# A change to a kernel

A Trainium2 kernel in raw Bass. Each change is traced through the code before it is run; then its result is given, and at the end why.

## The inputs

From the reference program:

~~~python
D_MODEL = 2048
BATCH = 1
SEQ = 256
DEPTH = 1
MIX_WIDTH = D_MODEL
HEAD_DIM = 128
SB_HEADS = 8
SB_WIDTH = SB_HEADS * HEAD_DIM
SB_BLOCK = 128
GLA_HEADS = 4
GLA_HEAD_V = HEAD_DIM
GLA_HEAD_K = HEAD_DIM // 2
GLA_WIDTH = GLA_HEADS * GLA_HEAD_V
GLA_KEY_WIDTH = GLA_HEADS * GLA_HEAD_K
GLA_GATE_RANK = 16
GLA_GATE_TAU = 16.0
GLA_CHUNK = 64
SGU_GROUPS = 4
SGU_WIDTH = MIX_WIDTH - SB_WIDTH - GLA_WIDTH
SGU_GROUP_DIM = SGU_WIDTH // SGU_GROUPS
SGU_CHUNK = 128
N_MIX_HEADS = MIX_WIDTH // HEAD_DIM
N_MEM = 256
XA_HEADS = 4
XA_HEAD_DIM = 128
XA_WIDTH = XA_HEADS * XA_HEAD_DIM
EPS = 1e-6
IN_SPLITS = [SB_WIDTH, SB_WIDTH, SB_WIDTH, SB_WIDTH,
             GLA_KEY_WIDTH, GLA_KEY_WIDTH, GLA_WIDTH, GLA_GATE_RANK, GLA_WIDTH,
             SGU_WIDTH, SGU_WIDTH, SGU_WIDTH]
IN_WIDTH = sum(IN_SPLITS)
IN_OFFSETS = [int(o) for o in np.cumsum(IN_SPLITS)[:-1]]
DEPTH_2 = 2
CHUNK = 64
N_A_LAYERS = DEPTH_2 // 2
N_B_LAYERS = DEPTH_2 - N_A_LAYERS
RWKV_HEAD = 64
def setup_inputs(seed=0):
    out = dict(first_inputs(seed))
    for name, value in second_inputs(seed + 1).items():
        if name != "x":
            out[name + "_2"] = value
    return out
def setup_inputs(seed=0):
    import zlib
    import numpy as np
    out = dict(_drawn_inputs(seed))
    spreads = {}
    factors = {'b_gla_gate': 3.434,
     'sgu_norm': 8.0,
     'b_sgu': 2.91,
     'out_norm': 3.677,
     'norm_xattn': 8.0,
     'norm_mem': 8.0,
     'final_norm_2': 21.704,
     'rwkv_w1_2': 4.114,
     'rwkv_w2_2': 4.175,
     'rwkv_a0_2': 2.694,
     'rwkv_k_k_2': 18.804,
     'rwkv_k_a_2': 4.657,
     'rwkv_lnx_w_2': 4.996,
     'rwkv_lnx_b_2': 4.99,
     'kv_norm_2': 16.824,
     'b_f_2': 4.356,
     'ffn_norm_2': 2.698}
    for name, (base, spread) in spreads.items():
        noise = np.random.default_rng([zlib.crc32(name.encode()), seed]).standard_normal(out[name].shape)
        drawn = base * np.exp(spread * noise) if base else spread * noise
        out[name] = __import__('jax').numpy.asarray(drawn.astype(out[name].dtype))
    for name, factor in factors.items():
        out[name] = (out[name] * factor).astype(out[name].dtype)
    return out
~~~

## The kernel

This version passes the check below. Parts that the changes do not touch are left out, as marked.

~~~python
from contextlib import ExitStack
import concourse.bass as bass
from concourse import mybir
F32 = mybir.dt.float32
F32R = mybir.dt.float32r
U8 = mybir.dt.uint8
ACT = mybir.ActivationFunctionType
ALU = mybir.AluOpType
AXX = mybir.AxisListType.X
P = 128
D = 2048
KT = D // P
S = 256
# ... lines 14 to 35 left out
def two_block_kernel(nc, a, out, stop=6):
# ... lines 37 to 43 left out
    with ExitStack() as ctx:
# ... lines 45 to 47 left out
        def at(name, tiles_at, shape, dt=F32):
            return nc.alloc_sbuf_tensor_at(name, shape, dt, offset=BASE + tiles_at * TILE)
        X = at("x_resid", 0, [P, KT, S])
        raw = [at(f"w_raw{i}", 16 + 4 * i, [P, HALF, P]) for i in range(4)]
        wh = [at(f"w_high{i}", 32 + 4 * i, [P, HALF, P], F32R) for i in range(4)]
        wl = [at(f"w_low{i}", 48 + 4 * i, [P, HALF, P], F32R) for i in range(4)]
        AHL, BHL = at("a_pair", 64, [P, 2, KT, S], F32R), at("b_pair", 96, [P, 2, KT, S], F32R)
        AH, AL, BH, BL = AHL[:, 0], AHL[:, 1], BHL[:, 0], BHL[:, 1]
        AF, BF = at("a_scratch", 64, [P, 32, S]), at("b_scratch", 96, [P, 32, S])
        G = at("g", 128, [P, 64, S])
        CHL = at("c_pair", 144, [P, 2, KT, S], F32R)
        CH, CL = CHL[:, 0], CHL[:, 1]
        UPH, UPL = at("first_high", 132, [P, 2, S], F32R), at("first_low", 134, [P, 2, S], F32R)
        FORGET, PICK = at("forget_pair", 189, [P, S], F32R), at("forget_pick", 190, [P, 2, P], F32R)
        LH, LL = at("lora_high", 184, [P, 4, S], F32R), at("lora_low", 188, [P, 4, S], F32R)
# ... lines 63 to 86 left out
        def sem(name):
            if name not in names:
                names[name] = ctx.enter_context(nc.semaphore(name))
            return names[name]
# ... lines 91 to 232 left out
        def both_halves(dve, dst, bank, parts=P):
# ... lines 234 to 494 left out
                        o = dve.scalar_tensor_tensor(out=b["S"][:, S * t:S * t + FW[t]], in0=q[s][:, S * t:S * t + FW[t]],
                                                     scalar=row, in1=cm[:, S - FW[t]:S], op0=ALU.add, op1=ALU.add)
# ... lines 497 to 501 left out
                        o = dve.tensor_reduce(stat[:, s, t:t + 1], b["S"][:, S * t:S * t + FW[t]], AXX, ALU.max, negate=True)
# ... lines 503 to 532 left out
        onehot, headrec = at("head_pick", 148, [P, 8, P], F32R), at("head_rows", 192, [P, S], F32R)
# ... lines 534 to 1642 left out
        def rw_layout():
            left = [[G, 0, 56], [AF, 0, 32]]
            def take(cnt, form=None):
                for piece in left:
# ... lines 1647 to 1655 left out
            for s in range(2):
# ... lines 1657 to 1664 left out
                d = {key: [take(2) for _ in range(2)] for key in ("at", "rt")}
# ... lines 1666 to 1669 left out
                d.update((key, take(1)) for key in ("bt", "kt", "v"))
# ... lines 1671 to 1677 left out
        RW_T, RW_C, RW_S = rw_layout()
        chunks = lambda t: t.rearrange("p (c n) -> p c n", n=P)
        rng = lambda h: slice(64 * h, 64 * h + 64)
# ... lines 1681 to 1717 left out
        def rw_pool(pool):
# ... lines 1719 to 1725 left out
            def load_values(j):
                for s in range(2):
                    if j:
                        pool.wait_ge(sem("rw_part"), part(j - 1, s, "tok"))
# ... lines 1730 to 1732 left out
                    pool.dma_start(RW_S[s]["v"], spill_ap[2, 2 * j + s]).then_inc(sem(f"rw_v{s}"), 16)
# ... lines 1734 to 1750 left out
                    pool.wait_ge(sem("rw_taken"), part(i, s, key))
# ... lines 1752 to 1770 left out
            def decayed(j):
                for s in range(2):
                    t, d = RW_T[s], RW_S[s]
                    pool.wait_ge(sem("rw_kk"), pv(j, s))
                    pool.tensor_tensor(t["av"], t["kk"], t["av"], ALU.mult).then_inc(sem("rw_ab"), 1)
                for s in range(2):
                    t, d = RW_T[s], RW_S[s]
                    pool.wait_ge(sem("rw_ab"), pv(j, s))
                    pool.wait_ge(sem("rw_exp"), pv(j, s))
                    pool.tensor_tensor(d["bt"], t["av"], t["ex"], ALU.mult).then_inc(sem("rw_bt"), 1)
                for s in range(2):
                    t, d = RW_T[s], RW_S[s]
# ... lines 1783 to 1825 left out
        def rw_scalar(act):
# ... lines 1827 to 1849 left out
            def decays(j, s):
                t, s1 = RW_T[s], RW_S[s]["s1"][j % 2]
# ... lines 1852 to 1858 left out
            def taken(i, key):
                for s in range(2):
                    act.wait_ge(sem("rw_part"), part(i, s, key))
                    act.activation(RW_C[s][key], bank4(3 * s + 2), ACT.Copy).then_inc(sem("rw_taken"), 1)
# ... lines 1863 to 1945 left out
                        act.activation(RW_C[s]["xsa"][:, 0:P], q[3 * s + 2][:, 320 * c:320 * c + P], ACT.Copy).then_inc(sem("rw_xc"), 1)
                    for s in range(2):
                        act.wait_ge(sem("rw_sa"), 4 * i + 2 * c + s + 1)
                        act.activation(RW_C[s]["xsa"][:, P:S], q[3 * s + 2][:, P - P * c:S - P * c], ACT.Copy).then_inc(sem("rw_sac"), 1)
                    if c == 0:
                        if i < LAST:
                            for s in range(2):
                                lower(j, s)
                        if i:
                            split_high(act, UP0 + fin + 4)
                        if i > 1:
                            high(i - 2)
            outputs(LAST)
            high(LAST - 1)
            spread_logs(LAST)
            spreads(LAST)
            high(LAST)
            split_high(act, UP0 + LAST + 4)
        def rw_tensor(pe):
            quads = lambda bank: q[bank][:, :].rearrange("p (h c n) -> p h c n", h=2, c=2)
            def up(j):
                slot = (UP0 + j) % 4
                flat = lambda w: w.rearrange("p k n -> p (k n)")
                high, low = (flat(wh[slot][:, :, :]), flat(wl[slot][:, :, :])) if j else (flat(UPH[:, :, :]), flat(UPL[:, :, :]))
                if j:
                    pe.wait_ge(sem("w_lo"), UP0 + j + 1)
                else:
                    pe.wait_ge(*after("first_lo"))
                for s in range(2):
                    if j:
                        pe.wait_ge(sem("rw_sig"), pv(j - 1, s))
                    if j == 1:
                        pe.wait_ge(sem("rw_bon"), pv(0, s))
                    for x in range(2):
                        o, c = q[3 * s + 2][:, S * x:S * x + S], slice(256 * x + P * s, 256 * x + P * s + P)
                        pe.matmul(o, high[0:96, c], LH[0:96, x, :], start=True, stop=False)
                        pe.matmul(o, high[0:96, c], LL[0:96, x, :], start=False, stop=False)
                        mm = pe.matmul(o, low[0:96, c], LH[0:96, x, :], start=False, stop=True)
                    mm.then_inc(sem("rw_up"), 1)
            def gate(j, s):
                slot = (UP0 + j) % 4
                flat = lambda w: w[slot][:, :, :].rearrange("p k n -> p (k n)")
                if j == 0:
                    pe.wait_ge(sem("w_lo"), UP0 + 1)
                pe.wait_ge(sem("rw_sd"), logged(j, s))
                o = q[3 * s][:, 0:S]
                for k in range(2):
                    c = slice(512 + 256 * k + P * s, 512 + 256 * k + P * s + P)
                    pe.matmul(o, flat(wh)[:, c], LH[:, 2 + k, :], start=k == 0, stop=False)
                    pe.matmul(o, flat(wh)[:, c], LL[:, 2 + k, :], start=False, stop=False)
                    mm = pe.matmul(o, flat(wl)[:, c], LH[:, 2 + k, :], start=False, stop=k == 1)
                mm.then_inc(sem("w_used" if s else "rw_gp"), 1)
            def squares(j):
                for s in range(2):
                    pe.wait_ge(sem("rw_sq"), pv(j, s))
                    if j > 1:
                        pe.wait_ge(sem("rw_ysq"), pv(j - 2, s))
                    pe.matmul(early(j, s)[0], bones[:], RW_T[s]["sq"], start=True, stop=True).then_inc(sem("rw_ss"), 1)
            def bonus(j):
                for s in range(2):
                    pe.wait_ge(sem("rw_rk"), pv(j, s))
                    pe.wait_ge(sem("rw_nrm"), logged(j, s))
                    pe.matmul(early(j, s)[1], bones[:], RW_T[s]["t"], start=True, stop=True).then_inc(sem("rw_bs"), 1)
            def spreads(i):
                for s in range(2):
                    pe.wait_ge(sem("rw_ysq"), pv(i, s))
                    pe.wait_ge(sem("rw_cp"), pv(min(i + 1, LAST), s))
                    pe.matmul(q[3 * s][:, S:2 * S], bones[:], RW_C[s]["ysq"], start=True, stop=True).then_inc(sem("rw_var"), 1)
            def systems(j, s):
                d = RW_S[s]
                pe.wait_ge(sem("rw_at"), pv(j, s))
                pe.wait_ge(sem("rw_bt"), pv(j, s))
                at = d["at"][j % 2]
                for h in range(2):
                    for c in range(2):
                        pe.matmul(quads(3 * s)[:, h, c, :], at[:, h, P * c:P * c + P], d["bt"][:, P * c:P * c + P], start=True, stop=True)
                for h in range(2):
                    for c in range(2):
                        for b in range(4):
                            r = slice(P * c + 32 * b, P * c + 32 * b + 32)
# ... lines 2026 to 2033 stand in the diff
                            pe.wait_ge(sem("rw_sig"), pv(i + 1, s))
# ... lines 2035 to 2044 stand in the diff
                    pe.wait_ge(sem("rw_taken"), part(i, s, "RK"))
                    pe.wait_ge(sem(f"rw_v{s}"), 16 * i + 16)
                    for x, src in enumerate((d["bt"][:, 0:P], d["kt"][:, 0:P])):
                        pe.transpose(q[3 * s + 2][:, P * x:P * x + P], src, ident[:])
                    if i == 0 and s == 0:
                        pe.wait_ge(*after("rw_ctr"))
                    for x in range(2):
                        mm = pe.matmul(q[3 * s + 2][:, P * (2 + x):P * (3 + x)], d["v"][:, P * x:P * x + P], kge[:], start=True, stop=True)
                    mm.then_inc(sem("rw_part"), 1)
            def last_rows(i):
                for s in range(2):
                    b = RW_C[s]
                    pe.wait_ge(sem("rw_sac"), 4 * i + 2 + s + 1)
                    for h in range(2):
                        mm = pe.matmul(ps[s][rng(h), P:S], b["xsa"][:, P + 64 * h:P + 64 * h + 64], b["RB"][:, 2 * h + 1, :],
                                       start=False, stop=True)
                    mm.then_inc(sem("rw_y"), 1)
            def inputs(i, only):
                for s in only:
                    b = RW_C[s]
                    pe.wait_ge(sem("rw_masked"), part(i, s, "AK", 6))
                    pe.wait_ge(sem("rw_taken"), part(i, s, "tok"))
                    for h in range(2):
                        mm = pe.matmul(q[3 * s + 2][:, 64 * h:64 * h + 64], b["AK"][:, 2 * h, :], b["tok"][:, 2, rng(h)], start=True, stop=True)
                    mm.then_inc(sem("rw_x"), 1)
            def joint(i):
                par = i % 2
                pe.wait_ge(sem("rw_u"), u_done(i, 0, 5))
                if i < LAST:
                    systems(i + 1, 0)
                pe.wait_ge(sem("rw_u"), u_done(i, 1, 5))
                for s in range(2):
                    b = RW_C[s]
                    pe.wait_ge(sem("rw_xc"), 4 * i + s + 1)
                    for h in range(2):
                        mm = pe.matmul(q[3 * s + 2][:, P + 64 * h:P + 64 * h + 64], b["U"][:, 2 * h, :], b["xsa"][:, rng(h)],
                                       start=True, stop=True)
                    mm.then_inc(sem("rw_sa"), 1)
                if i < LAST:
                    systems(i + 1, 1)
                for s in range(2):
                    b = RW_C[s]
                    pe.wait_ge(sem("rw_sac"), 4 * i + s + 1)
                    for h in range(2):
                        o, sa = q[3 * s + 2][rng(h), 256:320], b["xsa"][:, P + 64 * h:P + 64 * h + 64]
                        pe.matmul(o, b["tok"][:, 0, rng(h)], sa, start=True, stop=False)
                        mm = pe.matmul(o, b["tok"][:, 1, rng(h)], b["tok"][:, 2, rng(h)], start=False, stop=True)
                    mm.then_inc(sem("rw_s1"), 1)
                for s in range(2):
                    b = RW_C[s]
                    pe.wait_ge(sem("rw_masked"), part(i, s, "RK", 6))
                    if i < LAST:
                        pe.wait_ge(sem("rw_bon"), pv(i + 1, s))
                    else:
                        pe.wait_ge(sem("rw_ysq"), pv(i - 1, s))
                    for h in range(2):
                        o = ps[s][rng(h), 0:P]
                        pe.matmul(o, b["xsa"][:, P + 64 * h:P + 64 * h + 64], b["RB"][:, 2 * h, :], start=True, stop=False)
                        pe.matmul(o, b["tok"][:, 2, rng(h)], b["RK"][:, 2 * h, :], start=False, stop=True)
                for s in range(2):
                    b = RW_C[s]
                    for h in range(2):
                        pe.matmul(ps[s][rng(h), P:S], b["tok"][:, 3, rng(h)], b["RK"][:, 2 * h + 1, :], start=True, stop=False)
                for s in range(2):
                    b, d = RW_C[s], RW_S[s]
                    pe.wait_ge(sem("rw_s1c"), pv(i, s))
                    for h in range(2):
                        o = q[3 * s + 2][:, 320 + 64 * h:384 + 64 * h]
                        pe.matmul(o, b["AK"][:, 2 * h + 1, :], b["tok"][:, 3, rng(h)], start=True, stop=False)
                        mm = pe.matmul(o, d["at"][par][:, h, P:S], d["s1"][par][:, 0:64], start=False, stop=True)
                    mm.then_inc(sem("rw_x"), 1)
                for s in range(2):
                    d = RW_S[s]
                    for h in range(2):
                        pe.matmul(ps[s][rng(h), P:S], d["s1"][par][:, 0:64], d["rt"][par][:, h, P:S], start=False, stop=False)
                for s in range(2):
                    b = RW_C[s]
                    pe.wait_ge(sem("rw_xc"), 4 * i + 2 + s + 1)
                    for h in range(2):
                        mm = pe.matmul(q[3 * s + 2][:, 64 * h:64 * h + 64], b["U"][:, 2 * h + 1, :], b["xsa"][:, rng(h)],
# ... lines 2125 to 2136 left out
            for i in range(8):
                j, fin, par = i + 1, i - 1, i % 2
                for lv in range(6):
# ... lines 2140 to 2164 left out
                    elif lv == 1:
# ... lines 2166 to 2169 left out
                        products(i, "kt", "at")
                    elif lv == 2:
                        products(i, "bt", "rt")
# ... lines 2173 to 2222 left out
        def rw_vector(dve):
            st = Steps(dve, "rw_dve")
            def cleared():
                dve.wait_ge(sem("lora_done"), 4)
                for s in range(2):
                    dve.memset(RW_C[s]["Md"], 0.0)
                    for par in range(2):
                        dve.memset(RW_S[s]["rt"][par], 0.0)
                        o = dve.memset(RW_S[s]["at"][par], 0.0)
# ... lines 2232 to 2277 left out
            def decayed(j, only=range(2)):
                for s in only:
                    t, d = RW_T[s], RW_S[s]
                    dve.wait_ge(sem("rw_exp"), pv(j, s))
                    dve.wait_ge(sem("rw_kk"), pv(j, s))
                    for h in range(2):
                        o = dve.scalar_tensor_tensor(out=d["at"][j % 2][rng(h), h, :], in0=t["kk"][rng(h), :], scalar=-1.0, in1=t["sg"][rng(h), :],
                                                     op0=ALU.mult, op1=ALU.mult)
                    o.then_inc(sem("rw_at"), 1)
            def read(j):
                for s in range(2):
                    t, d = RW_T[s], RW_S[s]
                    for h in range(2):
                        o = dve.tensor_tensor(d["rt"][j % 2][rng(h), h, :], t["in"][rng(h), 0, :], t["cm"][rng(h), :], ALU.mult)
# ... lines 2292 to 2298 left out
            def bonus(j):
                for s in range(2):
                    d = RW_S[s]
# ... lines 2302 to 2320 left out
            def gated(i, k):
                for s in range(2):
                    y, d = RW_C[s]["y"][i % 2], RW_S[s]
# ... lines 2324 to 2365 left out
            for i in range(8):
# ... lines 2367 to 2405 left out
                for s in range(2):
                    s1 = RW_S[s]["s1"][par]
# ... lines 2408 to 2744 left out
~~~

## The check

Each version is built for the chip and then run in the instruction-level simulator with its race detector on. The run must end, and the outputs must be finite and agree with the reference within bounds. A version can fail by a data race, a semaphore race, a deadlock, NaN or inf, wrong values, a read of memory that it has not written, or a refusal by the build. The simulator fills memory that was never written with NaN and refuses most reads of bytes that still belong to an earlier tile. The race detector takes semaphore waits and drains, with what follows from them, as order. Queue order serves between TensorE's matmuls and transposes, except in the row-tile case below; on another engine it does not order a compute instruction's write after an earlier compute instruction's read, whatever the distance. It also counts as data races, when nothing orders them, two engines on one PSUM bank and 32-partition quadrant, reads included; two matmuls from different row tiles of one tiling mode into one bank and quadrant; and two Pool instructions in which different Q7 cores both read or both write the same 16 partitions, the cores being counted from each operand's start partition. A wait on an engine's compute instruction covers its earlier compute instructions. Most reads of SBUF or PSUM bytes last written under another tensor's name are refused, padding included.

## Change 1, to the kernel above

~~~diff
--- before.py
+++ after.py
@@ -2026,8 +2026,8 @@
                             mm = pe.matmul(block_out(3 * s + 1, S)[blk(b), 2 * h + c, :], at[:, h, r], d["bt"][:, r], start=True, stop=True)
                 mm.then_inc(sem("rw_mn"), 1)
             def products(i, left, right):
-                for s in range(2):
-                    d = RW_S[s]
+                nth = 3 * i + (0 if right == "at" else 1 if left == "bt" else 2)
+                for s in range(2):
                     pe.wait_ge(sem("rw_kt"), pv(i, s))
                     if right == "at":
                         if i < LAST:
@@ -2035,10 +2035,19 @@
                     else:
                         pe.wait_ge(sem("rw_rt"), pv(i, s))
                         pe.wait_ge(sem("rw_taken"), part(i, s, "AK" if left == "bt" else "RB"))
+                for crossed in range(2):
+                    if crossed:
+                        pe.wait_ge(sem("rw_first_heads"), nth + 1)
                     for c in range(2):
-                        mm = pe.matmul(quads(3 * s + 2)[:, :, c, :], d[left][:, P * c:P * c + P], d[right][i % 2][:, :, P * c:P * c + P],
-                                       start=True, stop=True)
-                    mm.then_inc(sem("rw_part"), 1)
+                        for s in range(2):
+                            h = s ^ crossed
+                            d = RW_S[s]
+                            mm = pe.matmul(quads(3 * s + 2)[:, h, c, :], d[left][rng(h), P * c:P * c + P],
+                                           d[right][i % 2][rng(h), h, P * c:P * c + P], start=True, stop=True)
+                            if crossed and c:
+                                mm.then_inc(sem("rw_part"), 1)
+                    if not crossed:
+                        mm.then_inc(sem("rw_first_heads"), 1)
             def tokens(i):
                 for s in range(2):
                     d = RW_S[s]
~~~

### Trace

1. The diff, hunk by hunk.
 - Hunk 1 adds `nth = 3 * i + (0 | 1 | 2)` in `products` and drops `d = RW_S[s]` from the first loop, which now holds only waits on `rw_kt`, `rw_sig`, `rw_rt` and `rw_taken`.
 - Hunk 2 replaces one matmul per (s, c), which contracted 128 partitions and covered both heads, with one per (crossed, c, s). Each contracts `rng(h)`, 64 partitions, into `quads(3 * s + 2)[:, h, c, :]`, in banks 2 and 5.
 - Hunk 2 also adds the semaphore `rw_first_heads`, incremented and waited on by TensorE, and issues the two `rw_part` increments in the `crossed and c` trips.

2. Do the values survive the halved contraction? `cleared` zeroes `RW_S[s]["rt"][par]` and `["at"][par]`. The later writers `d["at"][j % 2][rng(h), h, :]` and `d["rt"][j % 2][rng(h), h, :]` fill only head h's partitions in head h's plane. The old product for head 0 summed partitions 0-63 of real data plus 64-127 against zeros. The new one sums 0-63 only, and head 1 sums 64-127 only. The result is the same, and fewer bytes are read than before.

3. Shapes and operands. `d[left][rng(h), P*c:P*c+P]` is [64, 128], `d[right][i % 2][rng(h), h, ...]` is [64, 128], and the output is [128, 128], 512 bytes per partition. Both inputs start at partition 0 or 64, which are legal row positions, and the output starts at partition 0. `quads` splits 512 columns as h, c, n, so (h, c) starts at column 256h + 128c. The four combinations 0, 128, 256, 384 fill the bank, as the old strided output did. `systems` already uses the same slice form for its output.

4. Is every (s, h, c) written exactly once? With crossed = 0, h = s: bank 2 takes head 0 and bank 5 takes head 1, for c = 0 and 1. With crossed = 1, h = 1 - s: bank 2 takes head 1 and bank 5 takes head 0. That is eight matmuls covering four regions in each bank. Every one has `start=True, stop=True`, so clearing the written bits of the bank leaves the finished data in place, as the Trainium skill's PSUM page states.

5. Row tiles inside one call. Head 0 uses partitions 0-63 and head 1 uses 64-127, so they are different row tiles of one mode. Two such writes to one bank and quadrant would be a collision. In the first phase the issue order is bank 2/tile 0, bank 5/tile 64, bank 2/tile 0, bank 5/tile 64. No bank sees two row tiles. In the second phase bank 2 sees only tile 64 and bank 5 only tile 0.

6. Does anything order the two phases? The first phase ends with c = 1, s = 1, whose `mm` carries `then_inc(sem("rw_first_heads"), 1)`. The second begins with `pe.wait_ge(sem("rw_first_heads"), nth + 1)`. The increment is on the bank 5 matmul from tile 64, so is bank 2's last write from tile 0 covered? The check says that a wait on an engine's compute instruction covers its earlier compute instructions, and the Trainium skill's TensorE page says that matmuls end in program order, concurrent tiles included. The increment sits on the matmul itself, not on a trailing nop. The crossing is ordered.

7. Counts of the new semaphore. At i = 0 the call ("kt", "at") has nth 0, wait 1, and is the first increment. ("bt", "rt") has nth 1, wait 2. The remaining left/right pair, whose call is in left-out lines, has nth 2, wait 3; it must wait for `part(i, s, "RB")` to be taken, so it cannot precede the second. At i = 3 the waits are 10, 11, 12, and at i = 7 they are 22, 23, 24. One increment per call keeps pace provided each pair is called once per i; the third call is unseen. Only TensorE increments it, and in order, so no other increment can satisfy the wait.

8. Row tiles between calls. A call ends with bank 2 written from tile 64, and the next starts there from tile 0. Before ("bt", "rt") stands `wait_ge(rw_taken, part(i, s, "AK"))` for both s. That comes from ScalarE's `taken`, which first waits for `rw_part` of the same key and s. The previous writes are therefore complete and read. The "RB" wait does the same before the third call.

9. Neighbours in the same banks. `up` contracts 96 rows, `tokens`, `inputs` and `joint` contract 128, and none is the 64-row mode. Before the "at" call for i < 7, `rw_sig` at pv(i + 1, s) gates the reuse of `up`'s result. After the third call, `tokens` waits for `rw_taken` of "RK". At i = 7 no `rw_sig` wait is made; the third call of i = 6, which wrote these banks from the other row tile, is ordered before this call by that `rw_taken` wait in `tokens`. The new code issues no matmul with fewer waits ahead of it than before.

10. Can ScalarE be early on bank 2 or 5? In the last phase c = 1, s = 0 increments `rw_part` first, then s = 1. The order s = 0 then s = 1 is unchanged, so the values `part(i, s, key)` stand. At s = 0's increment all four bank 2 regions are complete: two by the phase wait and two by order. Reading bank 2 while bank 5 is still written concerns different banks.

11. Do the gathered waits close a cycle? Waits for s = 1 now come before s = 0's matmuls. Does any depend on s = 0's new `rw_part`? `taken(i, key)` handles both s for one key before another key, so "AK" for s = 1 needs only the previous call. `rw_rt` comes from `read`, which loops over both s. The `rw_kt` and `rw_sig` producers are in left-out lines. The printed lines show no dependence of s = 1's operands on s = 0's product of the same call. The self-wait on `rw_first_heads` follows its own increment in the queue, so it can be satisfied.

12. Release of `bt`, `kt`, `at`, `rt`. An overwrite gated on `rw_part` for s sees all of that s's reads issued at or before the incrementing matmul, which completion order covers. The dropped `d` is not used in the wait lines and is set again inside the new loop before use.

13. Weighing. The riskiest access is bank 2's head 1 write from row tile 64 after its head 0 write from row tile 0, and it is closed by `pe.wait_ge(sem("rw_first_heads"), nth + 1)`. Between calls the `rw_taken` waits close it. Some doubt remains over the unseen third call and the unseen producers. The forecast is that the version passes.

Verdict before the run: it passes the check (chance of passing: 87 in 100).

### Result

The version passed the check. It also gave the right result on a Trainium2 chip.

## Why change 1 passed

A near version failed with a data race:

~~~text
PsumBankConflict: PSUM bank conflict (core 0): Activation READ(side2) and the earlier PE WRITE(side2) both use PSUM bank 4, partitions 0-31, and nothing orders them: the earlier instruction is PE instruction #5239 and engine Activation is only synchronized with PE instructions through #5238.
Prior Instruction I-16668 :  PE Matmult out=[dt.float32@side2_set+384:[[512, 128], [1, 128]]] in=[dt.float32@g_66_set+1053568:[[16384, 64], [1, 128]], dt.float32@g_66_set+1056896:[[16384, 64], [1, 128]]] start_tensor_calc=True stop_tensor_calc=True tile_size=(64, 128) tile_position=(64, 0)  update:S[rw_part]++1
[cut]
~~~

From that version to this one:

~~~diff
--- before.py
+++ after.py
@@ -2040,6 +2040,6 @@
                         pe.wait_ge(sem("rw_first_heads"), nth + 1)
                     for c in range(2):
-                        for h in range(2):
-                            s = h ^ crossed
+                        for s in range(2):
+                            h = s ^ crossed
                             d = RW_S[s]
                             mm = pe.matmul(quads(3 * s + 2)[:, h, c, :], d[left][rng(h), P * c:P * c + P],
~~~

ScalarE's `taken` waits for `part(i, s, key)` on the one counter `rw_part`, s = 0 first, then reads `bank4(3 * s + 2)`. The first of the two increments in a call must therefore mean that s = 0's bank is finished. In the second phase `for s in range(2):` with `h = s ^ crossed` issues, at c = 1, s = 0/head 1 and then s = 1/head 0, so the increments come in the order 0, 1.

The near version had `for h in range(2):` and `s = h ^ crossed`. At crossed = 1, c = 1 it issued s = 1/head 0 first and s = 0/head 1 last. The first increment then belonged to s = 1. The message fits: Activation is ordered only through PE #5238, likely s = 1's matmul, and nothing orders its read of side2 after #5239's write. That matmul has offset +384 (256 + 128, head 1, c = 1), 64 rows, `tile_position=(64, 0)` and its own `rw_part` increment: the last matmul of s = 0. The rule is in the check and on the Trainium skill's PSUM page: two engines may not use one bank and quadrant unordered.

The other risk, row tiles 0 and 64 in one bank, is closed by the completion-attached `rw_first_heads` wait within a call, and by the `rw_taken` waits between calls.

The trace in hindsight. Step 10 decided it: "`rw_part` first, then s = 1", with each bank complete at its own increment. Steps 5, 6 and 8 close the row-tile risk, although step 13 ranks that above the increment order which the near version broke.

Step 1 is false in "banks 2 and 5": the code gives these as indices into `q`. The message places side2, likely `q[2]`, in PSUM bank 4. The later steps carry the same labels, and the argument needs only two distinct banks.

Steps 7 and 11 rested on left-out lines, the third call and the producers of `rw_kt` and `rw_sig`. The pass settles those doubts for the simulator, and the right result on the chip shows that the run ends there too.

To carry over. When a loop that feeds one counting semaphore is reordered, check that the increments still come in the order in which the consumer's thresholds name the buffers, and that each increment follows the last write to its own PSUM bank.
